# A change to a kernel

A Trainium2 kernel in Tile. Each change is traced through the code before it is run; then its result is given, and at the end why.

## The inputs

From the reference program:

~~~python
D_MODEL = 1024
BATCH = 1
SEQ = 256
DEPTH = 2
PLE_DIM = 256
D_FF = 2816
D_RNN = D_MODEL
RNN_BLOCKS = 16
RNN_BW = D_RNN // RNN_BLOCKS
CONV_W = 4
RG_C = 8.0
N_HEADS = 8
HEAD_DIM = 128
D_ATTN = N_HEADS * HEAD_DIM
Q_BLOCK = 128
N_IN = 2 * D_RNN + 3 * D_ATTN + N_HEADS + 2 * D_MODEL
EPS = 1e-6
GRID_W = 64
CTX_LEN = 256
CONV_WIDTH = 31
CONV_PAD = (CONV_WIDTH - 1) // 2
N_Q_HEADS = 16
N_KV_HEADS = 4
HEAD_DIM_2 = 64
WINDOW = 128
BLOCK = 128
ROPE_BASE = 10000.0
NORM_EPS = 1e-6
N_MOD = 9
N_CONV_LAYERS = (DEPTH + 1) // 2
N_ATTN_LAYERS = DEPTH // 2
Q_DIM = N_Q_HEADS * HEAD_DIM_2
KV_DIM = N_KV_HEADS * HEAD_DIM_2
_drawn_inputs = setup_inputs
def setup_inputs(seed=0):
    out = dict(first_inputs(seed))
    for name, value in second_inputs(seed + 1).items():
        if name != "x":
            out[name + "_2"] = value
    return out
def setup_inputs(seed=0):
    import zlib
    import numpy as np
    out = dict(_drawn_inputs(seed))
    spreads = {}
    factors = {'merge_b': 8.0,
     'rg_ba': 24.613,
     'rg_bx': 8.0,
     'q_norm': 5.802,
     'k_norm': 6.455,
     'ple_norm': 4.62,
     'ple_b_gate': 8.0,
     'conv_pw1_b_2': 8.0,
     'conv_dw_b_2': 5.441,
     'conv_ln_g_2': 2.688,
     'conv_ln_b_2': 7.131,
     'conv_pw2_b_2': 4.57,
     'attn_sink_2': 8.0}
    for name, (base, spread) in spreads.items():
        noise = np.random.default_rng([zlib.crc32(name.encode()), seed]).standard_normal(out[name].shape)
        drawn = base * np.exp(spread * noise) if base else spread * noise
        out[name] = __import__('jax').numpy.asarray(drawn.astype(out[name].dtype))
    for name, factor in factors.items():
        out[name] = (out[name] * factor).astype(out[name].dtype)
    return out
~~~

## The kernel

This version passes the check below. Parts that the changes do not touch are left out, as marked.

~~~python
import math
from contextlib import ExitStack, nullcontext
import numpy as np
import concourse.bass as bass
from concourse import mybir
from concourse._compat import with_exitstack
F32 = mybir.dt.float32
F32R = mybir.dt.float32r
BF16 = mybir.dt.bfloat16
AF = mybir.ActivationFunctionType
ALU = mybir.AluOpType
AX = mybir.AxisListType
PSUM = bass.MemoryType.PSUM
P = 128
D = 1024
KT = 8
S = 256
FF = 2816
FT = 22
EPS = 1e-6
NEG = -1.0e30
RG_C = 8.0
CONVW = 31
CPAD = 15
NPE = 12
BG_IN = 2.2
BG_OUT = 2.6
BG_PLE = 3.0
BG_X = 18.0
WARM = 14
BG_0 = 8.0
RPS = 2
AHEAD = 8
LATE = (7, 8)
NT256 = 6
NT512 = 4
WB = 5
NBIG = 14
ULEN = S + 2 * CPAD
_VSPEC = []
# ... lines 41 to 51 left out
VOFF = {}
NV = 0
# ... lines 54 to 56 left out
NVS = VOFF["ada_b0"][0]
_CSPEC = [("ident", 128), ("tri", 128), ("triT", 128), ("oneh", 8), ("rot", 128), ("cos", 256), ("sin", 256)]
COFF = {}
NC_ = 0
# ... lines 61 to 65 left out
    def put(n, a):
        o, w = COFF[n]
        c[: a.shape[0], o : o + w] = a
# ... lines 69 to 90 left out
def _lay_ffin(w):
    return w.reshape(KT, P, 2, FT, P).transpose(3, 1, 2, 0, 4).reshape(FT, P, 2 * KT * P)
def _lay_ffout(w):
    return w.reshape(FT, P, KT, P).transpose(2, 1, 0, 3).reshape(KT, P, FT * P)
def _lay_cols(w, width):
    n = w.shape[1] // width
    return w.reshape(KT, P, n, width).transpose(2, 1, 0, 3).reshape(n, P, KT * width)
def _lay_ws(w):
    n = w.shape[1] // (2 * P)
    return w.reshape(KT, P, n, 2, P).transpose(2, 1, 3, 0, 4).reshape(n, P, 2 * KT * P)
def _col(v):
    return v.reshape(-1, P).T
def layout(inputs):
# ... lines 104 to 109 left out
    def put(n, x):
        o, w = VOFF[n]
        vec[: x.shape[0], o : o + w] = x
# ... lines 113 to 132 left out
    out["vec"] = vec
    out["cs"] = np.broadcast_to(np.stack([a["c_2"][0], a["c_ctx_2"]]), (P, 2, D))
    out["cst"] = _constants()
    for l in range(2):
# ... lines 137 to 160 left out
        out[f"pT{l}"] = a["p"][l, 0].T.reshape(2, P, S).transpose(1, 0, 2).reshape(P, 2 * S)
        out[f"ada{l}"] = a["ada_w_2"][l].T.reshape(36, 2, P, D).transpose(0, 2, 1, 3)
    w = a["conv_pw1_w_2"][0]
    out["pw1"] = w.reshape(KT, P, 2, KT, P).transpose(3, 1, 2, 0, 4).reshape(KT, P, 2048)
# ... lines 165 to 175 left out
def tile_body(ctx, tc, I, out, stop=None, dbg=None):
    nc = tc.nc
    V, A, G, T = nc.vector, nc.scalar, nc.gpsimd, nc.tensor
    cp = ctx.enter_context(tc.tile_pool(name="cp", bufs=1))
    wp = ctx.enter_context(tc.tile_pool(name="wp", bufs=WB))
    big = ctx.enter_context(tc.tile_pool(name="big", bufs=NBIG))
    tp = ctx.enter_context(tc.tile_pool(name="tp", bufs=2))
    sp = ctx.enter_context(tc.tile_pool(name="sp", bufs=8))
    pm = ctx.enter_context(tc.tile_pool(name="pm", bufs=4, space=PSUM))
    pst = ctx.enter_context(tc.tile_pool(name="pst", bufs=3, space=PSUM))
    pad = ctx.enter_context(tc.tile_pool(name="pad", bufs=1, space=PSUM))
    uid = [0]
    def nm(s):
        uid[0] += 1
        return f"{s}_{uid[0]}"
    X = cp.tile([P, KT, 2 * S], F32, tag="X", name="X")
    vec = cp.tile([P, NVS], F32, tag="vec", name="vec")
    ones = cp.tile([P, P], F32, tag="ones", name="ones")
    V.memset(ones, 1.0)
    nc.sync.dma_start(vec[:, 0:8], I["vec"][:, 0:8])
    raw0 = wp.tile([P, 2048], F32, tag="wraw", name="wraw0", bufs=2)
# ... lines 197 to 200 left out
    def vc(n, j=0, w=1):
        return vec[:, VOFF[n][0] + j : VOFF[n][0] + j + w]
    mhalf = cp.tile([P, 8], F32, tag="mhalf", name="mhalf")
    V.memset(mhalf, -0.5)
    ident = cp.tile([P, P], F32, tag="ident", name="ident")
    identb = cp.tile([P, P], BF16, tag="identb", name="identb")
    tri = cp.tile([P, P], BF16, tag="trib", name="trib")
    triT = cp.tile([P, P], BF16, tag="triTb", name="triTb")
    oneh = cp.tile([40, 8], F32R, tag="onehr", name="onehr")
    def constants():
        nc.sync.dma_start(vec[:, 8:], I["vec"][:, 8:NVS])
        t = bigt([P, NC_])
        nc.sync.dma_start(t, I["cst"])
        c = lambda n: t[:, COFF[n][0] : COFF[n][0] + COFF[n][1]]
        V.tensor_copy(ident, c("ident"))
        V.tensor_copy(identb, c("ident"))
        V.tensor_copy(tri, c("tri"))
        V.tensor_copy(triT, c("triT"))
        V.tensor_copy(oneh, c("oneh")[:40])
    newest = [None, None]
    class Chunk:
        def __init__(self, src, E=2048, raw=None):
            if raw is None:
                raw = wp.tile([P, 2048], F32, tag="wraw", name=nm("wraw"), bufs=2)
                newest[0] = nc.sync.dma_start(raw[:, :E], src).ins
            self.p = []
            for o in range(0, E, 1024):
                e = min(1024, E - o)
                hi = wp.tile([P, 1024], F32R, tag="whi", name=nm("whi"))
                lo = wp.tile([P, 1024], F32R, tag="wlo", name=nm("wlo"))
                A.copy(hi[:, :e], raw[:, o : o + e])
                V.tensor_sub(lo[:, :e], raw[:, o : o + e], hi[:, :e])
                self.p.append((hi, lo))
        def __call__(self, t, w=P):
            hi, lo = self.p[t * w // 1024]
            o = t * w % 1024
            return hi[:, o : o + w], lo[:, o : o + w]
    load = Chunk
    def mm3(o, wh, wl, xh, xl, start, stop):
        T.matmul(o, wh, xh, start=start, stop=False)
        T.matmul(o, wh, xl, start=False, stop=False)
        newest[1] = T.matmul(o, wl, xh, start=False, stop=stop).ins
        return newest[1]
    def after(ins):
        return tc.issue_after(ins) if ins is not None else nullcontext()
    def ps(tag="mm"):
        pool = {"mm": pm, "st": pst, "ad": pad}[tag]
        return pool.tile([P, 512], F32, tag=tag, name=nm("ps" + tag))
    def tmp(w=S, tag=None, dt=F32, bufs=None):
        if tag is None:
            return tp.tile([P, w], dt, tag=f"t{w}", name=nm("tmp"), bufs=NT256 if w == S else NT512)
        return tp.tile([P, w], dt, tag=tag, name=nm("tmp"), bufs=bufs)
    def sm(w=2):
        return sp.tile([P, 8], F32, tag="sm", name=nm("sm"))[:, :w]
    def bigt(shape, dt=F32):
        n = 1
        for s_ in shape[1:]:
            n *= s_
        t = big.tile([P, 2048], dt, tag="big", name=nm("big"))[:, :n]
        if len(shape) == 3:
            t = t.rearrange("p (a b) -> p a b", a=shape[1])
        elif len(shape) == 4:
            t = t.rearrange("p (a b c) -> p a b c", a=shape[1], b=shape[2])
        return t
    class Sq:
        def __init__(self):
            self.n, self.last = 0, []
        def add(self, src):
            if self.n == 0:
                self.acc = tmp(S, "acc", bufs=4)
                G.tensor_tensor(out=self.acc, in0=src, in1=src, op=ALU.mult)
            elif self.n >= KT - 2:
                self.last.append(tmp())
                A.activation(self.last[-1], src, AF.Square)
            else:
                q = tmp()
                G.tensor_tensor(out=q, in0=src, in1=src, op=ALU.mult)
                G.tensor_tensor(out=self.acc, in0=self.acc, in1=q, op=ALU.add)
            self.n += 1
    def rs_cols(sq, inv, eps):
        p_ = ps("st")
        for i, q in enumerate([sq.acc] + sq.last):
            for m in range(2):
                T.matmul(p_[:, m : m + 1], q[:, m * P : (m + 1) * P], ones[:, 0:1], start=i == 0 and m == 0, stop=i == 2 and m == 1)
        return rs_psum(p_, inv, eps)
    def rs_psum(p_, inv, eps):
        v = sm()
        V.tensor_scalar(v, p_[:, 0:2], inv, eps, ALU.mult, ALU.add)
        r = sm()
        G.tensor_tensor(out=r, in0=v, in1=mhalf[:, 0:2], op=ALU.pow)
        return r
    def bcast(r):
        p_ = ps("st")
        for m in range(2):
            T.matmul(p_[:, m * P : (m + 1) * P], r[:, m : m + 1].to_broadcast([P, P]), ident, start=True, stop=True)
        R = tmp(S, "R")
        A.copy(R, p_[:, 0:S])
        return p_[:, 0:S], R
    def stt(o, a, s, b, op0, op1):
        V.scalar_tensor_tensor(o, a, s, b, op0, op1)
    def split(hi, lo, src):
        A.copy(hi, src)
        V.tensor_sub(lo, src, hi)
    class Pre:
        def __init__(self, gain):
            self.gain = gain
            self.h = None
        def add(self, n):
            if self.h is None:
                self.h = bigt([P, KT, S], F32R)
                self.l = bigt([P, KT, S], F32R)
                self.sq = Sq()
            x = X[:, n, 0:S]
            g = vc(self.gain, n)
            A.activation(self.h[:, n, :], x, AF.Copy, scale=g)
            stt(self.l[:, n, :], x, g, self.h[:, n, :], ALU.mult, ALU.subtract)
            self.sq.add(x)
        def done(self):
            self.r = rs_cols(self.sq, 1.0 / D, EPS)
            self.R = bcast(self.r)[1]
            self.Rb = self.R[:, None, :].to_broadcast([P, 2, S])
    def v2(ap):
        return ap.rearrange("p (a b) -> p a b", a=2)
    def gemm_pair(W, hh, hl):
        b = ps()
        ks = [(j, k) for j in range(2) for k in range(KT - 1)] + [(j, KT - 1) for j in range(2)]
        for j, k in ks:
            mm3(b[:, j * S : (j + 1) * S], *W(j * KT + k), hh[:, k, :], hl[:, k, :], j == 0 and k == 0, j == 1 and k == KT - 1)
        return b
    def ffn1st(pre, fi, fo, after, hook, first=None):
# ... lines 331 to 333 left out
        for f in range(FT):
            b = gemm_pair(first if first and f == 0 else load(I[fi][f]), pre.h, pre.l)
            t = tmp(512)
            V.tensor_tensor(out=v2(t), in0=v2(b), in1=pre.Rb, op=ALU.mult)
# ... lines 338 to 341 left out
            split(ah[f // 8][:, f % 8, :], al[f // 8][:, f % 8, :], a)
            hook("in", f)
        for n in range(KT):
            b = ps()
            for r in range(2):
                W = load(I[fo][n, :, r * 11 * P : (r + 1) * 11 * P], 11 * P)
# ... lines 348 to 352 left out
            after.add(n)
            hook("out", n)
    def softplus_table():
        c2 = cp.tile([P, 16], F32, tag="c2", name="c2")
# ... lines 357 to 374 left out
        m2 = cp.tile([P, 16], F32, tag="m2", name="m2")
        V.tensor_scalar(m2, c2, -2.0, None, ALU.mult)
        return c2, m2
    def atanh2(o, w, z, h):
        V.tensor_tensor(out=z, in0=w, in1=w, op=ALU.mult)
        V.tensor_scalar(h, z, 2.0 / 15, None, ALU.mult)
        for c in (13, 11, 9, 7, 5, 3):
            stt(h, h, 2.0 / c, z, ALU.add, ALU.mult)
        stt(o, h, 2.0, w, ALU.add, ALU.mult)
    def mix(l, pre, after):
# ... lines 385 to 389 left out
        em = sp.tile([P, 2], F32, tag="em", name=nm("em"), bufs=1)
        V.tensor_scalar(em, iv, EPS, None, ALU.mult)
        rk = sp.tile([P, 2], F32, tag="rk", name=nm("rk"), bufs=1)
# ... lines 393 to 414 left out
        dc = tp.tile([40, S], F32R, tag="dc", name=nm("dc"), bufs=1)
# ... lines 416 to 425 left out
        hb_a = sp.tile([P, 8], F32, tag="hba", name=nm("hba"), bufs=1)
        hb_x = sp.tile([P, 8], F32, tag="hbx", name=nm("hbx"), bufs=1)
        hmb = sp.tile([P, 16], F32, tag="hmb", name=nm("hmb"), bufs=1)
# ... lines 429 to 451 left out
        def lru_back(n):
            u, t_ = xb[:, n, :], th[:, n, :]
            stt(u, u, -1.0, t_, ALU.mult, ALU.mult)
            V.tensor_tensor_scan(t_, at[:, n, :], u, 0.0, ALU.mult, ALU.add)
# ... lines 456 to 462 left out
        def gemm_tok(W):
            b = ps()
            for m in range(2):
                for k in range(KT):
                    hx, lx = hh[:, k, m * P : (m + 1) * P], hl[:, k, m * P : (m + 1) * P]
                    mm3(b[:, m * S : (m + 1) * S], hx, lx, *W(k, S), k == 0, k == KT - 1)
            return b
# ... lines 470 to 490 left out
        qg = sp.tile([P, 1], F32, tag="qg", name=nm("qg"), bufs=1)
# ... lines 492 to 521 left out
            sm_ = sm()
            A.activation(p_[:, 0:P], s[:, 0:P], AF.Exp, bias=mx[:, 0:1], accum_out=sm_[:, 0:1])
            A.activation(p_[:, P : 3 * P], s[:, P : 3 * P], AF.Exp, bias=mx[:, 1:2], accum_out=sm_[:, 1:2])
            rc = sm()
            V.reciprocal(rc, sm_)
            V.tensor_scalar(p_[:, 0:P], p_[:, 0:P], rc[:, 0:1], None, ALU.mult)
            V.tensor_scalar(p_[:, P : 3 * P], p_[:, P : 3 * P], rc[:, 1:2], None, ALU.mult)
            pt = ps("st")
            for j in range(3):
                T.transpose(pt[:, j * P : (j + 1) * P], p_[:, j * P : (j + 1) * P], ident)
            pT = tmp(512)[:, 0 : 3 * P]
            A.copy(pT, pt[:, 0 : 3 * P])
            o = ps("ad")
            v0, v1 = vt[:, 0, h * P : (h + 1) * P], vt[:, 1, h * P : (h + 1) * P]
            T.matmul(o[:, 0:P], v0, pT[:, 0:P], start=True, stop=True)
            T.matmul(o[:, P:S], v0, pT[:, P:S], start=True, stop=False)
            T.matmul(o[:, P:S], v1, pT[:, S : 3 * P], start=False, stop=True)
            A.copy(oh[:, h, :], o[:, 0:S])
            V.tensor_tensor(out=ol[:, h, :], in0=o[:, 0:S], in1=oh[:, h, :], op=ALU.subtract)
        def rgate(c):
            b = gemm_pair(load(I[f"rgate{l}"][c]), hh, hl)
            t = tmp(512)
            V.tensor_tensor(out=v2(t), in0=v2(b), in1=Rb, op=ALU.mult)
            A.activation(t, t, AF.Gelu_apprx_tanh)
            g = ya[:, 2 * c : 2 * c + 2, :].rearrange("p a b -> p (a b)")
            V.tensor_tensor(out=g, in0=g, in1=t, op=ALU.mult)
            split(yh[:, 2 * c : 2 * c + 2, :].rearrange("p a b -> p (a b)"), yl[:, 2 * c : 2 * c + 2, :].rearrange("p a b -> p (a b)"), g)
        tg = [bigt([P, KT, S]), bigt([P, KT, S])]
        def mgate(i, c):
            b = gemm_pair(load(I[("ga", "gb")[i] + str(l)][c]), hh, hl)
            t = tmp(512)
            V.tensor_tensor(out=v2(t), in0=v2(b), in1=Rb, op=ALU.mult)
            for j in range(2):
                n = 2 * c + j
                A.activation(tg[i][:, n, :], t[:, j * S : (j + 1) * S], AF.Tanh, bias=hmb[:, i * 8 + n : i * 8 + n + 1], scale=0.5)
        for c in range(4):
            head(2 * c)
            mgate(0, c)
            lru_back(2 * c)
            head(2 * c + 1)
            mgate(1, c)
            lru_back(2 * c + 1)
        for c in range(4):
            rgate(c)
        for c in range(4):
            b = gemm_pair(load(I[f"watt{l}"][c]), oh, ol)
            g = tg[1][:, 2 * c : 2 * c + 2, :].rearrange("p a b -> p (a b)")
            stt(g, g, 1.0, b, ALU.add, ALU.mult)
        mh = bigt([P, KT, S], F32R)
        ml = bigt([P, KT, S], F32R)
        for c in range(4):
            b = gemm_pair(load(I[f"wrnn{l}"][c]), yh, yl)
            g0 = tg[0][:, 2 * c : 2 * c + 2, :].rearrange("p a b -> p (a b)")
            g1 = tg[1][:, 2 * c : 2 * c + 2, :].rearrange("p a b -> p (a b)")
            stt(g0, g0, 1.0, b, ALU.add, ALU.mult)
            V.tensor_tensor(out=g0, in0=g0, in1=g1, op=ALU.add)
            split(mh[:, 2 * c : 2 * c + 2, :].rearrange("p a b -> p (a b)"), ml[:, 2 * c : 2 * c + 2, :].rearrange("p a b -> p (a b)"), g0)
        for c in range(4):
            b = gemm_pair(load(I[f"wo{l}"][c]), mh, ml)
            for j in range(2):
                x = X[:, 2 * c + j, 0:S]
                stt(x, b[:, j * S : (j + 1) * S], 0.5, x, ALU.mult, ALU.add)
                after.add(2 * c + j)
    def ple(l, pre, after, hook):
        pre.done()
        praw = tmp(512)
        nc.sync.dma_start(praw, I[f"pT{l}"])
        phl = bigt([P, 4, S], F32R)
        ph, pl = phl[:, 0:2, :], phl[:, 2:4, :]
        split(ph.rearrange("p a b -> p (a b)"), pl.rearrange("p a b -> p (a b)"), praw)
        hb = sp.tile([P, 8], F32, tag="hba", name=nm("hba"), bufs=1)
        V.tensor_scalar(hb, vc(f"ple_b{l}", 0, 8), 0.5, None, ALU.mult)
        W = load(I[f"pp{l}"])
        pj = bigt([P, KT, S])
        for c in range(4):
            q = ps()
            for j in range(2):
                for k in range(2):
                    mm3(q[:, j * S : (j + 1) * S], *W((2 * c + j) * 2 + k), ph[:, k, :], pl[:, k, :], k == 0, k == 1)
            A.copy(pj[:, 2 * c : 2 * c + 2, :].rearrange("p a b -> p (a b)"), q)
        for c in range(4):
            b = gemm_pair(load(I[f"pg{l}"][c]), pre.h, pre.l)
            t = tmp(512)
            V.tensor_tensor(out=v2(t), in0=v2(b), in1=pre.Rb, op=ALU.mult)
            for j in range(2):
                n = 2 * c + j
                tj = t[:, j * S : (j + 1) * S]
                A.activation(tj, tj, AF.Tanh, bias=hb[:, n : n + 1], scale=0.5)
                stt(tj, tj, 1.0, pj[:, n, :], ALU.add, ALU.mult)
                x = X[:, n, 0:S]
                stt(x, tj, 0.5, x, ALU.mult, ALU.add)
                after.add(n)
            hook("ple", c)
    mods = cp.tile([P, 2, 72, 2], F32, tag="mods", name="mods")
    class Modulation:
        def __init__(self):
            self.todo = [(l, g) for l in range(2) for g in range(36)]
            self.cs = self.here = self.made = None
        def begin(self):
            self.cs = bigt([P, 2, D])
            with after(newest[0]):
                nc.sync.dma_start(self.cs, I["cs"])
            A.activation(self.cs, self.cs, AF.Silu)
        def step(self, l, more=True):
            if self.made:
                raw, o = self.made
                for i in range(2):
                    A.activation(raw[:, i], raw[:, i], AF.Copy, accum_out=o[:, i, 0:1])
                self.made = None
            if self.here:
                raw, o = self.made = self.here
                for i in range(2):
                    junk = tp.tile([P, D], BF16, tag="junk", name=nm("junk"), bufs=1)
                    V.scalar_tensor_tensor(junk, raw[:, i], 1.0, self.cs[:, 1], ALU.mult, ALU.mult, accum_out=o[:, i, 1:2])
                    G.tensor_tensor(out=raw[:, i], in0=raw[:, i], in1=self.cs[:, 0], op=ALU.mult)
                self.here = None
            if more and self.todo and self.todo[0][0] == l:
                g = self.todo.pop(0)[1]
                raw = bigt([P, 2, D])
                with after(newest[0]):
                    nc.sync.dma_start(raw, I[f"ada{l}"][g])
                self.here = raw, mods[:, l, 2 * g : 2 * g + 2, :]
        def end(self, l):
            while self.here or self.made:
                self.step(l, False)
            if not self.todo or self.todo[0][0] != l:
                bias = tmp()[:, 0:72]
                o = VOFF[f"ada_b{l}"][0]
                nc.sync.dma_start(bias, I["vec"][:, o : o + 72])
                V.tensor_tensor(out=mods[:, l], in0=mods[:, l], in1=bias[:, :, None].to_broadcast([P, 72, 2]), op=ALU.add)
    ada = Modulation()
    class Closing:
        def __init__(self):
            self.sq, self.gq = Sq(), Sq()
        def add(self, n):
            x = X[:, n, 0:S]
            self.sq.add(x)
            g = vc("final_norm", n)
            if n == 0:
                self.ga = tmp(S, "acc", bufs=4)
                A.activation(self.ga, x, AF.Square, scale=g)
            else:
                q = tmp()
                A.activation(q, x, AF.Square, scale=g)
                V.tensor_tensor(out=self.ga, in0=self.ga, in1=q, op=ALU.add)
        def cols(self):
            r1 = rs_cols(self.sq, 1.0 / D, EPS)
            p_ = ps("st")
            for m in range(2):
                T.matmul(p_[:, m : m + 1], self.ga[:, m * P : (m + 1) * P], ones[:, 0:1], start=True, stop=True)
            v, r12 = sm(), sm()
            V.tensor_tensor(out=v, in0=r1, in1=r1, op=ALU.mult)
            stt(v, p_[:, 0:2], 1.0 / D, v, ALU.mult, ALU.mult)
            V.tensor_scalar(v, v, EPS, None, ALU.add)
            G.tensor_tensor(out=r12, in0=v, in1=mhalf[:, 0:2], op=ALU.pow)
            V.tensor_tensor(out=r12, in0=r12, in1=r1, op=ALU.mult)
            return r1, r12
    def col(s):
        return slice(s * S, (s + 1) * S)
    def prepare(l):
        for i in range(3):
            sc = mods[:, l, 24 * i + 8 : 24 * i + 16, :]
            stt(sc, sc, 1.0, vc(f"norm_g{l}", 8 * i, 8)[:, :, None].to_broadcast([P, 8, 2]), ALU.add, ALU.mult)
            if i != 1:
                gt = mods[:, l, 24 * i + 16 : 24 * i + 24, :]
                V.tensor_scalar(gt, gt, 0.5, None, ALU.mult)
    def mod(l, i, what, n, s):
        j = 24 * i + 8 * what + n
        return mods[:, l, j, s : s + 1]
    class Act:
        def __init__(self, nt=KT, streams=(0, 1)):
            w = S * len(streams)
            self.o, self.per = streams[0] * S, 2048 // w
            self.hs, self.ls = [[bigt([P, self.per, w], F32R) for _ in range(-(-nt // self.per))] for _ in range(2)]
        def h(self, n, c):
            return self.hs[n // self.per][:, n % self.per, c.start - self.o : c.stop - self.o]
        def l(self, n, c):
            return self.ls[n // self.per][:, n % self.per, c.start - self.o : c.stop - self.o]
    def modnorm(l, i, s, r, H, gain=None):
        Rs = bcast(r)
        for n in range(KT):
            t = tmp()
            g = mod(l, i, 1, n, s) if gain is None else gain[:, n : n + 1]
            stt(t, X[:, n, col(s)], g, Rs[n >= RPS], ALU.mult, ALU.mult)
            A.activation(H.h(n, col(s)), t, AF.Identity, bias=mod(l, i, 0, n, s))
            stt(H.l(n, col(s)), t, mod(l, i, 0, n, s), H.h(n, col(s)), ALU.add, ALU.subtract)
    class After:
        def __init__(self):
            self.sq = [Sq(), Sq()]
        def add(self, n, s):
            self.sq[s].add(X[:, n, col(s)])
        def r(self, s):
            return rs_cols(self.sq[s], 1.0 / D, EPS)
    BOTH = slice(0, 2 * S)
    def pair_s(Ws, H, s, tag="mm"):
        bs = [ps(tag) for _ in Ws]
        js = [(i, j) for i in range(len(Ws)) for j in range(2)]
        order = [(k, q) for k in range(KT) for q in js] if len(Ws) > 1 else [(k, q) for q in js for k in range(KT)]
        for k, (i, j) in order:
            mm3(bs[i][:, j * S : (j + 1) * S], *Ws[i](j * KT + k), H.h(k, col(s)), H.l(k, col(s)), k == 0 and j == 0, k == KT - 1 and j == 1)
        return bs
    def pair_j(W, H):
        bs = [ps(), ps()]
        for j, b in enumerate(bs):
            for k in range(KT):
                mm3(b, *W(j * KT + k), H.h(k, BOTH), H.l(k, BOTH), k == 0, k == KT - 1)
        return bs
    def no_hook(*_):
        pass
    class Feed:
        def __init__(self, l, i, fi, fo):
            self.l, self.i, self.fi, self.fo = l, i, I[fi], I[fo]
        def ins(self, a, f0, f1, H, streams, hook=no_hook, f=None):
            both = len(streams) == 2
            f = f0 if f is None else f
            def use(f, c, g, u):
                t = tmp(512)[:, : c.stop - c.start] if both else tmp()
                A.activation(t, g, AF.Silu)
                V.tensor_tensor(out=t, in0=t, in1=u, op=ALU.mult)
                split(a.h(f - f0, c), a.l(f - f0, c), t)
            while f < f1:
                m = 2 if f == 0 and f1 > 1 else 1
                if m == 2 or not both:
                    Ws = [load(self.fi[f + q]) for q in range(m)]
                    for s in streams[::-1]:
                        for q, b in enumerate(pair_s(Ws, H, s)):
                            use(f + q, col(s), b[:, 0:S], b[:, S:512])
                else:
                    use(f, BOTH, *pair_j(load(self.fi[f]), H))
                f += m
                hook("in", f)
        def outs(self, a, f0, f1, streams, after=None, hook=no_hook, tail=None):
            both = len(streams) == 2
            nf = f1 - f0
            cuts = [(0, nf)] if nf <= 16 else [(0, 11), (11, nf)]
            n = 0
            while n < KT:
                m = 2 if n == 6 and after and both else 1
                Ws = [[load(self.fo[n + e, :, (f0 + p) * P : (f0 + q) * P], (q - p) * P) for p, q in cuts] for e in range(m)]
                for c in [BOTH] if both and m == 1 else [col(s) for s in streams[::-1]]:
                    for e in range(m):
                        b = ps()
                        for j in range(nf):
                            W, o = (Ws[e][0], 0) if j < cuts[0][1] else (Ws[e][1], cuts[1][0])
                            mm3(b[:, 0 : c.stop - c.start], *W(j - o), a.h(j, c), a.l(j, c), j == 0, j == nf - 1)
                        for s in streams[::-1]:
                            if c.start <= s * S < c.stop:
                                x = X[:, n + e, col(s)]
                                stt(x, b[:, s * S - c.start : s * S - c.start + S], mod(self.l, self.i, 2, n + e, s), x, ALU.mult, ALU.add)
                                if after:
                                    after.add(n + e, s)
                    if m == 2 and tail and c.start:
                        tail()
                n += m
                hook("out", n)
        def run(self, H, after, streams, hook=no_hook, tail=None):
            cut = (0, 11, FT) if len(streams) == 2 else (0, FT)
            for f0, f1 in zip(cut, cut[1:]):
                a = Act(f1 - f0, streams)
                self.ins(a, f0, f1, H, streams, hook)
                self.outs(a, f0, f1, streams, after if f1 == FT else None, hook, tail)
    class Conformer:
        def __init__(self, l, s, npe):
            self.l, self.s, self.npe = l, s, npe
            self.C = bigt([P, KT, S])
        def front(self, H):
            s, npe = self.s, self.npe
            self.acc = tmp(S, "acc", bufs=4)
            U = {}
            Uhl = bigt([P, 3, 2, ULEN], F32R) if npe else None
            self.marks = marks = {}
            def head(n):
                with after(marks.get(n - 2)):
                    b = pair_s([load(I["pw1"][n])], H, s)[0]
                t = tmp()
                A.activation(t, b[:, S:512], AF.Sigmoid, bias=vc("pw1_b", 8 + n))
                u = U[n] = tp.tile([P, ULEN], F32, tag="U", name=nm("U"), bufs=2)
                G.memset(u[:, 0:CPAD], 0.0)
                G.memset(u[:, CPAD + S : ULEN], 0.0)
                stt(u[:, CPAD : CPAD + S], b[:, 0:S], vc("pw1_b", n), t, ALU.add, ALU.mult)
                if not npe:
                    return
                Us = Uhl[:, n % 3]
                split(Us[:, 0], Us[:, 1], u)
                whl = sp.tile([P, 2, npe], F32, tag="whl", name=nm("whl"), bufs=2)
                dw = vc("dw_w", n * CONVW, npe)
                A.copy(whl[:, 0].bitcast(F32R), dw)
                V.tensor_tensor(out=whl[:, 1], in0=dw, in1=whl[:, 0], op=ALU.subtract)
                pc = ps("st")
                for j in range(npe):
                    dg = tp.tile([P, 2, P], F32R, tag="t256", name=nm("dg"), bufs=NT256)
                    A.activation(dg[:, 0, :], ident, AF.Copy, scale=whl[:, 0, j : j + 1])
                    G.tensor_scalar(dg[:, 1, :], ident, whl[:, 1, j : j + 1], None, ALU.mult)
                    marks[n] = mm3(pc[:, 0:S], dg[:, 0, :], dg[:, 1, :], Us[:, 0, j : j + S], Us[:, 1, j : j + S], j == 0, j == npe - 1)
                A.activation(self.C[:, n, :], pc[:, 0:S], AF.Identity, bias=vc("dw_b", n))
            head(0)
            yield 2.8
            for n in range(KT):
                if n + 1 < KT:
                    head(n + 1)
                    yield 2.8
                c, u = self.C[:, n, :], U.pop(n)
                w = lambda j: vc("dw_w", n * CONVW + j)
                if not npe:
                    V.tensor_scalar(c, u[:, 0:S], w(0), vc("dw_b", n), ALU.mult, ALU.add)
                for j in range(npe or 1, CONVW):
                    stt(c, u[:, j : j + S], w(j), c, ALU.mult, ALU.add)
                    yield 0.4
                if n == 0:
                    G.tensor_copy(self.acc, c)
                elif n < KT - 1:
                    G.tensor_tensor(out=self.acc, in0=self.acc, in1=c, op=ALU.add)
        def norm(self):
            s, C = self.s, self.C
            p_ = ps("st")
            T.matmul(p_[:, 0:S], ones, self.acc, start=True, stop=False)
            self.marks[KT] = T.matmul(p_[:, 0:S], ones, C[:, KT - 1, :], start=False, stop=True).ins
            mu = tmp()
            A.activation(mu, p_[:, 0:S], AF.Copy, scale=1.0 / D)
            pv = ps("st")
            for n in range(KT):
                c = C[:, n, :]
                V.tensor_tensor(out=c, in0=c, in1=mu, op=ALU.subtract)
                q = tmp()
                A.activation(q, c, AF.Square)
                for m in range(2):
                    T.matmul(pv[:, m : m + 1], q[:, m * P : (m + 1) * P], ones[:, 0:1], start=n == 0 and m == 0, stop=n == KT - 1 and m == 1)
            R = bcast(rs_psum(pv, 1.0 / D, EPS))[1]
            self.Z = Act(KT, (s,))
            for n in range(KT):
                c = C[:, n, :]
                stt(c, c, vc("ln_g", n), R, ALU.mult, ALU.mult)
                A.activation(c, c, AF.Silu, bias=vc("ln_b", n))
                split(self.Z.h(n, col(s)), self.Z.l(n, col(s)), c)
        def back(self, after, parts=((0, 1), (2,), (3,))):
            l, s = self.l, self.s
            for cs_ in parts:
                for c, b in zip(cs_, pair_s([load(I["pw2"][c]) for c in cs_], self.Z, s)):
                    for j in range(2):
                        n = 2 * c + j
                        t = tmp()
                        A.activation(t, b[:, j * S : (j + 1) * S], AF.Identity, scale=mod(l, 1, 2, n, s), bias=bg2[:, n, s : s + 1])
                        x = X[:, n, col(s)]
                        V.tensor_tensor(out=x, in0=x, in1=t, op=ALU.add)
                        after.add(n, s)
    def attend(l, H, after):
        xs = col(0)
        aux = big.tile([P, 2048], F32, tag="big", name=nm("big"))
        nc.sync.dma_start(aux[:, 0:640], I["cst"][:, COFF["rot"][0] :])
        rot, cos, sin = aux[:, 0:P], aux[:, P : P + S], aux[:, P + S : 640]
        kT = aux[:, 640:1664].rearrange("p (a b) -> p a b", a=2)
        half = (slice(0, 64), slice(64, P))
        vt = bigt([P, 4, 256])
        Wv, Wk = load(I["av"][0]), load(I["ak"][0])
        def keys_values(h):
            b = ps()
            for m in range(2):
                tb = slice((2 * h + m) * P, (2 * h + m + 1) * P)
                for k in range(KT):
                    mm3(b[:, m * S : (m + 1) * S], H.h(k, tb), H.l(k, tb), *Wv(k, S), k == 0, k == KT - 1)
            A.copy(vt[:, 2 * h : 2 * h + 2, :].rearrange("p a b -> p (a b)"), b)
            return pair_s([Wk], H, h)[0]
        b = keys_values(1)
        for t in range(2):
            A.copy(kT[:, t, P : 3 * P], b[:, t * S : (t + 1) * S])
        def rope(dst, src, scale):
            t, u = tmp(512), tmp(512)
            A.activation(t, src, AF.Copy, scale=scale)
            pr = ps("st")
            T.matmul(pr, rot, t, start=True, stop=True)
            G.tensor_tensor(out=v2(t), in0=v2(t), in1=cos[:, None, :].to_broadcast([P, 2, S]), op=ALU.mult)
            V.tensor_tensor(out=v2(u), in0=v2(pr), in1=sin[:, None, :].to_broadcast([P, 2, S]), op=ALU.mult)
            r = lambda x: x.rearrange("p (a b c) -> p a b c", a=2, b=2)
            V.tensor_tensor(out=dst, in0=r(t), in1=r(u), op=ALU.add)
        rope(kT.rearrange("p a (b c) -> p a b c", c=P)[:, :, ::3, :], keys_values(0), 1.0)
        kh = bigt([P, 2, 2, 512], F32R)
        kl = bigt([P, 2, 512], F32R)
        for t in range(2):
            for f in range(2):
                for to in (f, 1 - f):
                    A.copy(kh[half[to], t, f, :], kT[half[f], t])
                V.tensor_tensor(out=kl[half[f], t], in0=kT[half[f], t], in1=kh[half[f], t, f, :], op=ALU.subtract)
        qs = [bigt([P, KT, S], F32R) for _ in range(2)]
        o = Act(KT, (0,))
        heads = [h for t in range(8) for h in (8 * (t // 4) + t % 4, 8 * (t // 4) + 4 + t % 4)]
        def queries(c):
            b = pair_s([load(I["aq"][c])], H, 0, "st" if c == 3 else "mm")[0]
            q = tmp(512)
            rope(q.rearrange("p (a b c) -> p a b c", a=2, b=2), b, 0.125)
            q = v2(q)
            for f in range(2):
                n = slice(2 * c, 2 * c + 2)
                A.copy(qs[f][half[f], n, :], q[half[f]])
                V.tensor_tensor(out=qs[f][half[1 - f], n, :], in0=q[half[f]], in1=qs[f][half[f], n, :], op=ALU.subtract)
        def scores(h):
            t, f = h // 2, h % 2
            sink = vc("sink", heads[h])
            mx, su, es, ng = sm(), sm(), sm(), sm()
            ss, pr = [], []
            for qb in range(2):
                m = slice(3 * P, 4 * P) if qb == 0 else slice(0, P)
                qc = slice(qb * P, (qb + 1) * P)
                b = ps("mm")
                T.matmul(b, qs[f][:, t, qc], kh[:, t // 4, f, :], start=True, stop=False)
                T.matmul(b[:, m], identb, tri if qb == 0 else triT, start=False, stop=False)
                T.matmul(b, qs[f][half[f], t, qc], kl[half[f], t // 4, :], start=False, stop=True)
                V.tensor_reduce(mx[:, qb : qb + 1], b, AX.X, ALU.max)
                ss.append(b)
            V.tensor_scalar(ng, mx, sink, -1.0, ALU.max, ALU.mult)
            yield
            for qb in range(2):
                pr.append(tmp(512))
                A.activation(pr[qb], ss[qb], AF.Exp, bias=ng[:, qb : qb + 1], accum_out=su[:, qb : qb + 1])
            A.activation(es, ng, AF.Exp, bias=sink)
            yield
            V.tensor_tensor(out=su, in0=su, in1=es, op=ALU.add)
            V.reciprocal(su, su)
            for qb in range(2):
                V.tensor_scalar(pr[qb], pr[qb], su[:, qb : qb + 1], None, ALU.mult)
            yield pr
        def turn(pr, pp):
            for hk in range(2):
                pt = ps("st")
                for kb in range(2):
                    for qb in range(2):
                        T.transpose(pt[:, kb * S + qb * P : kb * S + (qb + 1) * P], pr[qb][:, (2 * hk + kb) * P : (2 * hk + kb + 1) * P], ident)
                A.copy(pp[:, hk, :], pt)
        def values(t, pair):
            ob = ps("ad")
            for kb in range(4):
                for f in range(2):
                    kv = 2 * (t // 4) + f
                    T.matmul(ob[half[f], 0:S], vt[:, (0, 2, 3, 1)[kb], kv * 64 : kv * 64 + 64], pair[f][:, kb // 2, (kb % 2) * S : (kb % 2 + 1) * S], start=kb == 0, stop=kb == 3, tile_position=(0, 64 * f))
            split(o.h(t, xs), o.l(t, xs), ob[:, xs])
        queries(0)
        queries(1)
        queries(2)
        N = 2 * KT
        g = {h: scores(h) for h in range(N)}
        for h in range(2):
            next(g[h])
        queries(3)
        next(g[0])
        next(g[1])
        pr = next(g[0])
        for h in range(N):
            if h + 2 < N:
                next(g[h + 2])
            nx = next(g[h + 1]) if h + 1 < N else None
            if h % 2 == 0:
                pp = bigt([P, 2, 2, 512])
            turn(pr, pp[:, h % 2])
            if h + 2 < N:
                next(g[h + 2])
            if h % 2:
                values(h // 2, [pp[:, 0], pp[:, 1]])
            pr = nx
        for c in range(4):
            b = pair_s([load(I["ao"][c])], o, 0)[0]
            for j in range(2):
                n = 2 * c + j
                x = X[:, n, xs]
                stt(x, b[:, j * S : (j + 1) * S], mod(l, 1, 2, n, 0), x, ALU.mult, ALU.add)
                after.add(n, 0)
    def dump(s=0):
        for n in range(KT):
            nc.sync.dma_start(out[:, n, :], X[:, n, col(s)])
    warm = pst.tile([P, 512], F32, tag="st", name="warm")
    A.activation(sm(1), ones[:, 0:1], AF.Silu)
    for _ in range(WARM):
        T.matmul(warm[:, 0:P], ones, ones, start=True, stop=True)
    pre = Pre("ffn1_norm0")
    for n in range(KT):
        pre.add(n)
    first = Chunk(None, raw=raw0)
    constants()
    c2, m2 = softplus_table()
    class Background:
        def __init__(self):
            self.q, self.credit = [], 0.0
        def run(self, us):
            self.credit += us
            while self.q and self.credit > 0:
                c = next(self.q[0], None)
                if c is None:
                    self.q.pop(0)
                else:
                    self.credit -= c
            if not self.q:
                self.credit = 0.0
    back = Background()
    SLACK = {"in": BG_IN, "out": BG_OUT, "ple": BG_PLE}
    def hook_ada(l):
        def hook(kind, i):
            if (kind, i) == ("in", 0):
                ada.begin()
            elif kind == "in" and i % 3:
                ada.step(l)
            elif kind == "out" and i < KT - 1:
                ada.step(l, i < KT - 3)
                if i == KT - 2:
                    ada.end(l)
        return hook
    def hook_b0(kind, i):
        hook_ada(0)(kind, i)
        if (kind, i) == ("in", 3):
            nc.sync.dma_start(X[:, :, S : 2 * S], I["ctx0"])
        if (kind, i) == ("in", 7):
            c = After()
            for n in range(KT):
                c.add(n, 1)
            V.tensor_copy(rctx, c.r(1))
    def hook_bg(kind, i):
        back.run(SLACK[kind])
    def hook_x(kind, i):
        back.run(SLACK[kind])
        hook_ada(1)(kind, i)
    def ctx_norm(cv):
        cv.norm()
        yield 10.0
    rctx = sp.tile([P, 2], F32, tag="rctx", name="rctx", bufs=1)
    bg2 = cp.tile([P, 8, 2], F32, tag="bg2", name="bg2")
    for l in range(2):
        p1 = Pre(f"mix_norm{l}")
        ffn1st(pre, f"fi_a{l}", f"fo_a{l}", p1, hook_bg if l else hook_ada(0), None if l else first)
        if stop == f"ffn1_{l}":
            return dump()
        p2 = Pre(f"ffn2_norm{l}")
        mix(l, p1, p2)
        if stop == f"mix_{l}":
            return dump()
        p3 = Pre(f"ple_norm{l}")
        ffn1st(p2, f"fi_b{l}", f"fo_b{l}", p3, hook_bg if l else hook_b0)
        if stop == f"ffn2_{l}":
            return dump()
        pre = Closing() if l else Pre("ffn1_norm1")
        if l == 0:
            prepare(0)
            V.tensor_tensor(out=bg2, in0=mods[:, 0, 40:48, :], in1=vc("pw2_b", 0, 8)[:, :, None].to_broadcast([P, 8, 2]), op=ALU.mult)
            H = Act(KT, (1,))
            modnorm(0, 0, 1, rctx, H)
        ple(l, p3, pre, hook_bg)
        if stop == f"ple_{l}":
            return dump()
        if l == 0:
            cur = After()
            Feed(0, 0, "fi_c0", "fo_c0").run(H, cur, (1,), hook_ada(1))
            if stop == "b2ffn1c_0":
                return dump(1)
            H = Act(KT, (1,))
            modnorm(0, 1, 1, cur.r(1), H)
            cc_ = Conformer(0, 1, 0)
            back.q += [cc_.front(H), ctx_norm(cc_)]
    H = Act(KT, (0,))
    r1, r12 = pre.cols()
    gg = sp.tile([P, 8], F32, tag="gg", name="gg", bufs=1)
    V.tensor_tensor(out=gg, in0=vc("final_norm", 0, 8), in1=mods[:, 0, 8:16, 0], op=ALU.mult)
    modnorm(0, 0, 0, r12, H, gain=gg)
    R = bcast(r1)[1]
    for n in range(KT):
        x = X[:, n, col(0)]
        stt(x, x, vc("final_norm", n), R, ALU.mult, ALU.mult)
    if stop == "first":
        return dump()
    back.run(1e9)
    nxt = After()
    cc_.back(nxt, ((0, 1),))
    cur = After()
    Feed(0, 0, "fi_c0", "fo_c0").run(H, cur, (0,), hook_x)
    if stop == "b2ffn1_0":
        return dump()
    H = Act(KT, (0,))
    modnorm(0, 1, 0, cur.r(0), H)
    cx = Conformer(0, 0, NPE)
    back.q.append(cx.front(H))
    back.run(BG_0)
    cc_.back(nxt, ((2,), (3,)))
    Hc = Act(KT, (1,))
    V.tensor_copy(rctx, nxt.r(1))
    modnorm(0, 2, 1, rctx, Hc)
    ff = Feed(0, 2, "fi_d0", "fo_d0")
    a = Act(AHEAD)
    for f in range(AHEAD):
        late = f - (AHEAD - len(LATE))
        if late < 0:
            back.run(BG_X)
        elif late == 0:
            back.run(1e9)
            cx.norm()
        with after(cx.marks[LATE[late]] if late >= 0 else None):
            ff.ins(a, 0, f + 1, Hc, (1,), f=f)
    cx.back(nxt)
    if stop in ("b2mid_0", "b2midc_0"):
        return dump("c" in stop)
    H = Act()
    modnorm(0, 2, 0, nxt.r(0), H)
    modnorm(0, 2, 1, rctx, H)
    nxt = After()
    ff.ins(a, 0, AHEAD, H, (0,))
    ff.outs(a, 0, AHEAD, (0, 1))
    a = Act(FT - AHEAD)
    ff.ins(a, AHEAD, FT, H, (0, 1))
    prepare(1)
    H = Act()
    ff.outs(a, AHEAD, FT, (0, 1), nxt, no_hook, lambda: modnorm(1, 0, 1, nxt.r(1), H))
    if stop in ("b2ffn2_0", "b2ffn2c_0"):
        return dump("c" in stop)
    modnorm(1, 0, 0, nxt.r(0), H)
    cur = After()
    H2 = []
    def tail():
        H2.append(Act())
        modnorm(1, 1, 1, cur.r(1), H2[0])
    Feed(1, 0, "fi_c1", "fo_c1").run(H, cur, (0, 1), tail=tail)
    if stop in ("b2ffn1_1", "b2ffn1c_1"):
        return dump("c" in stop)
    H = H2[0]
    modnorm(1, 1, 0, cur.r(0), H)
    nxt = After()
    attend(1, H, nxt)
    if stop == "b2mid_1":
        return dump()
    H = Act(KT, (0,))
    modnorm(1, 2, 0, nxt.r(0), H)
    nxt = After()
    Feed(1, 2, "fi_d1", "fo_d1").run(H, nxt, (0,))
    R = bcast(nxt.r(0))[0]
# ... lines 1149 to 1153 left out
_OUT = (P, KT, S)
def kernel(**inputs):
# ... lines 1156 to 1160 left out
    I = {n: nc.dram_tensor(n, a.shape, mybir.dt.from_np(a.dtype), kind="ExternalInput").ap() for n, a in arrays.items()}
    out = nc.dram_tensor("out", _OUT, F32, kind="ExternalOutput").ap()
# ... lines 1163 to 1168 left out
~~~

## The check

Each version is built for the chip and then run in the instruction-level simulator with its race detector on. The run must end, and the outputs must be finite and agree with the reference within bounds. A version can fail by a data race, a semaphore race, a deadlock, NaN or inf, wrong values, a read of memory that it has not written, or a refusal by the build. The simulator fills memory that was never written with NaN and refuses most reads of bytes that still belong to an earlier tile. Tile gives a tile its slot at its first write; tiles of one tag take their slots in the order in which the code first writes them, while other ready work may be reordered; a deadlock over slots is found when the kernel is built.

## Change 1, to the kernel above

~~~diff
--- before.py
+++ after.py
@@ -644,6 +644,7 @@
         def end(self, l):
             while self.here or self.made:
                 self.step(l, False)
+            self.cs = None
             if not self.todo or self.todo[0][0] != l:
                 bias = tmp()[:, 0:72]
                 o = VOFF[f"ada_b{l}"][0]
@@ -679,6 +680,7 @@
     def col(s):
         return slice(s * S, (s + 1) * S)
     def prepare(l):
+        assert not ada.todo or ada.todo[0][0] > l
         for i in range(3):
             sc = mods[:, l, 24 * i + 8 : 24 * i + 16, :]
             stt(sc, sc, 1.0, vc(f"norm_g{l}", 8 * i, 8)[:, :, None].to_broadcast([P, 8, 2]), ALU.add, ALU.mult)
@@ -749,7 +751,7 @@
                 else:
                     use(f, BOTH, *pair_j(load(self.fi[f]), H))
                 f += m
-                hook("in", f)
+                hook("in", f - 1)
         def outs(self, a, f0, f1, streams, after=None, hook=no_hook, tail=None):
             both = len(streams) == 2
             nf = f1 - f0
@@ -773,7 +775,7 @@
                     if m == 2 and tail and c.start:
                         tail()
                 n += m
-                hook("out", n)
+                hook("out", n - 1)
         def run(self, H, after, streams, hook=no_hook, tail=None):
             cut = (0, 11, FT) if len(streams) == 2 else (0, FT)
             for f0, f1 in zip(cut, cut[1:]):
@@ -1013,11 +1015,13 @@
     SLACK = {"in": BG_IN, "out": BG_OUT, "ple": BG_PLE}
     def hook_ada(l):
         def hook(kind, i):
-            if (kind, i) == ("in", 0):
+            if (kind, i) == ("out", KT - 1):
+                return
+            if ada.cs is None:
                 ada.begin()
             elif kind == "in" and i % 3:
                 ada.step(l)
-            elif kind == "out" and i < KT - 1:
+            elif kind == "out":
                 ada.step(l, i < KT - 3)
                 if i == KT - 2:
                     ada.end(l)
~~~

### Trace

1. The hunks in order.
 - `end`: sets `self.cs = None` after the drain loop; a Python reference to a "big" tile.
 - `prepare`: a build-time assertion on `ada.todo`.
 - `Feed.ins`: hook index becomes `f - 1`.
 - `Feed.outs`: hook index becomes `n - 1`.
 - `hook_ada`: returns at ("out", 7); begins when `ada.cs is None`, not at ("in", 0); steps on the remaining "out" indices. This touches which call allocates `cs` (tag "big", 14 slots), and how many `ada{l}` groups are loaded into `mods`.

2. Is `cs` set to None while still needed? `step` reads `self.cs[:, 1]` and `self.cs[:, 0]` only under `if self.here`. The loop `while self.here or self.made` empties both before the new line. On the "out" side: index 4 loads the last raw, 5 moves it from here to made, 6 does the ScalarE accumulation, then `end` runs. Index 7 hits the new return. The tile itself keeps its recorded accessors, so dropping the name changes no dependency.

3. Layer 0 counts. The body of `ffn1st` prints `hook("in", f)` for f = 0..21 and `hook("out", n)` for n = 0..7. At f = 0 `cs` is None, so `begin`. Steps at 1, 2, 4, 5, ..., 19, 20: 21 values less 7 multiples of 3, so 14 loads. "out" 0..4 adds 5: 19. `end(0)` finds `todo[0] == (0, 19)`, skips the bias. In `hook_b0` f = 0 begins again, and 17 groups remain against 19 calls; the surplus calls fail `self.todo[0][0] == l` and load nothing. `end(0)` then sees layer 1 first and adds the bias once. `prepare(0)` asserts 1 > 0, which holds.

4. Layer 1 counts: do the shifted indices lose a group? `Feed` with one stream uses `cut = (0, FT)`. First trip f = 0 has m = 2, so f becomes 2 and the hook gets 1; then 2, 3, ..., last f = 22 gives 21. Index 1 finds `cs` None and begins. Loading steps: 2, 4, 5, 7, 8, 10, 11, 13, 14, 16, 17, 19, 20 = 13. In `outs`, m is 1 because `both` is false; indices run 0..7, and 0..4 load: 5. That makes 18 per Feed and 36 over the two Feeds, exactly the list.

5. The earlier code, for comparison: "in" 2..22 gave 14 loads, "out" 1..4 gave 4, also 18. It never reached ("in", 0) in a Feed and kept the `cs` of `hook_b0`. The new count therefore leaves no `mods` column unwritten. First `end(1)` skips the bias at `(1, 18)`; the second sees an empty list and adds it. `prepare(1)` runs later with `todo` empty, so its assertion holds.

6. Is the reloaded `cs` the same data, and ordered? `begin` allocates `bigt([P, 2, D])`, 2048 columns, loads `I["cs"]` whole and applies Silu in place on ScalarE. At index 2 only a raw is loaded; the first multiply by `cs` comes at index 4. Tile orders DMA, Silu, and the VectorE and GpSimd reads by tile accesses. All operands are SBUF, so GpSimd is not asked to reach PSUM.

7. Do the two extra allocations exhaust "big"? First Feed: `pre.h`, `pre.l` 2; H 2; `a` ceil(22/8) = 3 each, so 6; raws at most 3; `cs` 1: 14. Before, the old `cs` occupied that same place. Second Feed: H 2, `a` 6, Z of the context conformer 2 (its `back` still owes parts 2 and 3), raws 3, `cs` 1: 14 again. Between the Feeds the slot is now free, where it was held through the second `mix`.

8. Could the new `cs` DMA stall SyncE ahead of a weight load that its slot depends on? It sits in `with after(newest[0])`, behind the newest `wraw` load, and at index 1 only the first two `a` tiles have been written. The slots it may wait for belong to finished phases whose loads are all earlier. No cycle appears.

9. Other hook users: `hook_b0` tests 3 and 7 but runs only under `ffn1st`, whose indices did not move. `hook_x` uses only `SLACK[kind]` besides `hook_ada(1)`, and its queue was emptied by `back.run(1e9)`. `no_hook` ignores its arguments.

10. Weighing: no fault was found. The riskiest new access is the `cs` reload inside each Feed; `if ada.cs is None: ada.begin()` with the 13 + 5 count closes it for data, and the unchanged peak of 14 closes it for slots. The forecast is a pass.

Verdict before the run: it passes the check (chance of passing: 91 in 100).

### Result

The version passed the check. It also gave the right result on a Trainium2 chip.

## Why change 1 passed

A near version read memory that it had not written, or went out of bounds:

~~~text
RuntimeError: Attempt to read data for sbuf tensor mods_98 (id: 16) accessed memory that's partially uninitialized
~~~

From that version to this one:

~~~diff
--- before.py
+++ after.py
@@ -681,4 +681,5 @@
         return slice(s * S, (s + 1) * S)
     def prepare(l):
+        assert not ada.todo or ada.todo[0][0] > l
         for i in range(3):
             sc = mods[:, l, 24 * i + 8 : 24 * i + 16, :]
@@ -751,5 +752,5 @@
                     use(f, BOTH, *pair_j(load(self.fi[f]), H))
                 f += m
-                hook("in", f)
+                hook("in", f - 1)
         def outs(self, a, f0, f1, streams, after=None, hook=no_hook, tail=None):
             both = len(streams) == 2
@@ -775,5 +776,5 @@
                         tail()
                 n += m
-                hook("out", n)
+                hook("out", n - 1)
         def run(self, H, after, streams, hook=no_hook, tail=None):
             cut = (0, 11, FT) if len(streams) == 2 else (0, FT)
~~~

The place that could most easily break is the number of `ada1` groups loaded. `if ada.cs is None:` now spends a hook call on `ada.begin()`, and 36 groups must be loaded over two Feeds before `prepare(1)` reads `mods`. With `hook("in", f - 1)` and `hook("out", n - 1)` each Feed begins at 1, loads 13 times on "in" and at 0 to 4 on "out": 18, twice 36.

The near version passed `f` and `n` unshifted. Its first Feed began at 2 and loaded at 13 further "in" indices and at "out" 1 to 4: 17. `end(1)` at 6 cleared `cs`; 7 returned; 8, which the new `hook_ada` no longer excludes, began again. The second Feed therefore stepped at 2 as well: 14 + 4 = 18. The total is 35, so group 35 (columns 70 and 71) stayed unwritten and the bias was skipped. The message names `mods_98` as partially uninitialized; the read is likely `gt` for i = 2, columns 64 to 71, in `prepare(1)`.

By count, `hook("out", n - 1)` alone restores 18 per Feed (not run). The rule is the code's: every column of `mods` for layer `l` is written before `prepare(l)`; the checker refuses a read of one that is not.

The trace in hindsight. The forecast was right. Step 4 decided it: 13 + 5 loads per Feed, 36 in all, which recounts correctly; step 5's older 14 + 4 does too. The counts of 19 and 17 in step 3 and both sums of 14 "big" tiles in step 7 also hold. Step 8's "No cycle appears" was an argument about slot order rather than a full trace; the completed build and run settle it, and the chip run agreed. The trace did not test what an unshifted index 8 would do, which is where the near version began again.

To carry over. When a callback's start condition moves from a fixed index to a state test, list every index each caller passes, the last included, and count the work calls left against the items that must be written before the consumer reads them.
